# A change to a kernel

A Trainium2 kernel in raw Bass. Each change is traced through the code before it is run; then its result is given, and at the end why.

## The inputs

From the reference program:

~~~python
D_MODEL = 1024
BATCH = 1
SEQ = 256
DEPTH = 1
CHUNK = 64
EPS = 1e-6
GLA_HEADS = 4
GLA_DK = 128
GLA_DV = 128
GLA_LOWRANK = 16
GLA_TAU = 16.0
GLA_QK = GLA_HEADS * GLA_DK
GLA_V = GLA_HEADS * GLA_DV
SGU_GROUPS = 4
SGU_GROUP_DIM = 128
SGU_BLOCK = 128
SGU_W = SGU_GROUPS * SGU_GROUP_DIM
PEER_HEADS = 8
PEER_DKEY = 256
PEER_NKEYS = 128
PEER_TOPK = 16
PEER_EXPERTS = PEER_NKEYS * PEER_NKEYS
PEER_TOKEN_BLOCK = 128
IN_COLS = (GLA_QK, GLA_QK, GLA_V, GLA_V, GLA_LOWRANK, SGU_W, SGU_W, D_MODEL, D_MODEL)
IN_WIDTH = sum(IN_COLS)
ATTN_HEADS = 8
ATTN_QK_DIM = 32
ATTN_V_DIM = 2 * ATTN_QK_DIM
ATTN_WIDTH = ATTN_HEADS * ATTN_V_DIM
Q_BLOCK = 128
SSM_HEADS = 16
SSM_HEAD_DIM = 64
SSM_WIDTH = SSM_HEADS * SSM_HEAD_DIM
SSM_GROUPS = 2
SSM_HEADS_PER_GROUP = SSM_HEADS // SSM_GROUPS
SSM_STATE = 128
CONV_WIDTH = 4
CHUNK_2 = 128
MIX_WIDTH = ATTN_WIDTH + SSM_WIDTH
D_FF = 2816
Q_COLS = ATTN_HEADS * 2 * ATTN_QK_DIM
K_COLS = ATTN_HEADS * 2 * ATTN_QK_DIM
def setup_inputs(seed=0):
    out = dict(first_inputs(seed))
    for name, value in second_inputs(seed + 1).items():
        if name != "x":
            out[name + "_2"] = value
    return out
def setup_inputs(seed=0):
    import zlib
    import numpy as np
    out = dict(_drawn_inputs(seed))
    spreads = {}
    factors = {'gla_norm_g': 7.925,
     'sgu_ln_g': 11.824,
     'sgu_ln_b': 11.82,
     'sgu_b': 8.311,
     'lambda_q1_2': 8.0,
     'lambda_k1_2': 6.248,
     'lambda_k2_2': 45.925,
     'attn_subln_g_2': 3.068,
     'conv_b_2': 3.429,
     'ffn2_post_g_2': 3.571,
     'norm2_g': 2.829}
    for name, (base, spread) in spreads.items():
        noise = np.random.default_rng([zlib.crc32(name.encode()), seed]).standard_normal(out[name].shape)
        drawn = base * np.exp(spread * noise) if base else spread * noise
        out[name] = __import__('jax').numpy.asarray(drawn.astype(out[name].dtype))
    for name, factor in factors.items():
        out[name] = (out[name] * factor).astype(out[name].dtype)
    return out
~~~

## The kernel

This version passes the check below. Parts that the changes do not touch are left out, as marked.

~~~python
import math
from contextlib import ExitStack
import concourse.bass as bass
from concourse import mybir
P = 128
T, D = 256, 1024
NT, NK = T // P, D // P
RING = 3
PART = 1024
ITEM = 2 * PART
NBUF = 3
EPS = 1e-6
# ... lines 13 to 15 left out
SPARSE = 96
# ... lines 17 to 31 left out
SSM_H, SSM_G, SSM_P = 16, 2, 64
XC = 12
CONVW = 4
# ... lines 35 to 49 left out
S_MIX = S_FFA + 3 * NF
S_XB, S_AQ, S_AK, S_AV, S_ZZ = (S_MIX + 4 * n for n in (0, 3, 4, 5, 6))
# ... lines 52 to 64 left out
def _part(main=None, other=None):
    global _parts, _counted
    if main is None and other is None:
# ... lines 68 to 132 left out
_use(("cum", "act"), *[(f"ss{i}", "act") for i in range(4)], ("cb", "dve"))
_by_feature("ak0", "ak1", "dve", "dve")
_use(*[(f"ss{i}", "act") for i in range(4, 8)])
for _r in range(4):
    _use(*[(f"at{i}", "dve") for i in range(4 * _r, 4 * _r + 4)])
# ... lines 138 to 151 left out
MAIN_AT = {name: i for i, (name, _) in enumerate(MAIN)}
# ... lines 153 to 179 left out
for _name, _k in TSTAGES:
    for _j in range(_k):
        _i = T_AT[_name] + _j
        if _name in FOUR_BANKS:
            T_BANK.append((6, 7, 4, 5)[(_j + 2 * (_name == "yb")) % 4])
        elif _name == "ffa":
            T_BANK.append(_j)
        elif _name == "ext":
            T_BANK.append((4, 5, 0, 1)[_j])
        else:
            T_BANK.append(SSM_BANKS[_j] if _name == "ssm" else 6 + _i % 2)
STREAMS = {"n1": (0, "norm1"), "ya": (0, "gla"), "yb": (4, None), "mg": (0, None), "n2": (0, "norm2"),
           "ffa": (0, "ffa"), "mix": (0, "mix"), "att": (0, "subln"), "ssm": (0, "ssm"), "ffb": (0, "ffb")}
STREAM_AT, _n = {}, 0
for _name, _k in TSTAGES:
    if _name in STREAMS:
        STREAM_AT[_name] = _n
        _n += _k
def reader_of(stage, j):
    return {"pt": 1, "ext": 0}.get(stage, (T_AT[stage] + j) % 2)
def reads_upto(i, who):
    return sum(1 for _, e in MAIN[:i + 1] if e == who)
def program(nc, x, panels1, experts, peer_u, peer_v, ffa, panels2, ffb, cols, conv_cols, w_low, w_gate_up, w_sgu, k12,
            w_dt, row_ln, row_post, row_small, row_lam, out):
    f32 = mybir.dt.float32
    u32 = mybir.dt.uint32
    ALU = mybir.AluOpType
    ACT = mybir.ActivationFunctionType
    AX = mybir.AxisListType.X
    f32r = mybir.dt.float32r
    bf16 = mybir.dt.bfloat16
    ctx = ExitStack()
    with ctx:
        def sb(name, shape, dt=f32):
            return ctx.enter_context(nc.sbuf_tensor(name, shape, dt))
        def sem(name):
            return ctx.enter_context(nc.semaphore(name))
        raw = sb("raw", [P, RING, ITEM])
        weights_at = nc.sbuf_base
        whi = sb("whi", [P, NBUF, PART], f32r)
# ... lines 220 to 225 stand in the diff
        XT = sb("XT", [P, NK, 2, T], f32r)
        xt_plain = nc.alloc_sbuf_tensor_at("xt_plain", [P, 2 * NK * T], f32, offset=xt_at)
        XTh, XTl = XT[:, :, 0, :], XT[:, :, 1, :]
        HAh, HAl = sb("HAh", [P, 2, T], f32r), sb("HAl", [P, 2, T], f32r)
        sel = sb("sel", [P, 3, T])
        i1T, i2T, gT = sel[:, 0], sel[:, 1], sel[:, 2]
        ident = sb("ident", [P, P])
        C = sb("C", [P, NCOLS + 2])
        small = sb("small", [P, 24])
        nst = small[:, 0:20].rearrange("p (a n) -> p a n", a=2)
        warm = [small[:, 20 + n:21 + n] for n in range(4)] + [C[:, NCOLS:NCOLS + 1]]
        eps = C[:, NCOLS + 1:NCOLS + 2]
        ps = ctx.enter_context(nc.psum_tensor("ps", [P, 8, 512], f32))
        hst = arena[:, P * T - 64:].rearrange("p (a b n) -> p a b n", a=2, b=2)
        def col(name, k=0):
            a, n = COLS[name]
            k = k % n if n == 1 else k
            assert k < n
            return C[:, a + k:a + k + 1]
        class Cut:
            def __init__(self, at=0):
                self.at = at
            def __call__(self, *dims):
                n = math.prod(dims)
                v = arena[:, self.at:self.at + n]
                self.at += n
                assert self.at <= P * T - 64, self.at
                if len(dims) == 2:
                    v = v.rearrange("p (a b) -> p a b", a=dims[0])
                if len(dims) == 3:
                    v = v.rearrange("p (a b c) -> p a b c", a=dims[0], b=dims[1])
                return v
        QP_AT = 2 * D
        CONST_AT = 28096
        TAIL_AT = 29440
        WORK_AT = P * TD
        cut = Cut()
        XN = cut(NT, D)
        Kk, V, R, SU, SV = (cut(NT, 512) for _ in range(5))
        GA, GB = cut(NT, D), cut(NT, D)
        L, ZA, O, OSQ = (cut(NT, 512) for _ in range(4))
# ... lines 267 to 271 left out
        cut = Cut(QP_AT)
        QP = cut(16, T)
        cut = Cut(CONST_AT)
# ... lines 275 to 281 left out
        assert cut.at <= TAIL_AT
        G = Cut()(P, TD)
        cut = Cut(WORK_AT)
        XF = cut(NK, TD)
        XROWS = Cut(cut.at)(3, D)
# ... lines 287 to 290 left out
        IOTA = cut(P)
        PST = cut(NT, PEER_H)
        assert cut.at <= CONST_AT
        SEL = Cut(WORK_AT + NK * TD + D + 2 * 16 * P)(SPARSE)
        OT = Cut(WORK_AT + NK * TD + 3 * D)(NK, T)
        cut = Cut(CONST_AT)
        IDF, GS = cut(16, TOPK), cut(NT, P)
        IA, IB = cut(P), cut(P)
        CIA = cut(P).bitcast(u32)
        assert cut.at <= CONST_AT + P + 512 + T
        cut = Cut(TAIL_AT)
        BEST = cut(NT, P)
        CI = cut(NT, P).bitcast(u32)
        CAND = cut(2, 256)
        I1S, I2S = cut(NT, P), cut(NT, P)
        HS, AS = cut(PICKS), cut(PICKS)
        ROWS = cut(PICKS).bitcast(u32)
        GATES = Cut(TAIL_AT)(PICKS)
        DG = Cut(cut.at)(NT, P)
        PICK = cut(TOPK * P // 2).bitcast(bf16).rearrange("p (j n) -> p j n", j=TOPK)
        cut = Cut()
        XN2 = cut(NT, D)
        XRAW = cut(XC, T + CONVW - 1)
        XBC = cut(XC, T)
        Z = cut(NT, D)
        AQ, AK = cut(4, T), cut(4, T)
        AV = cut(NT, 512)
        XS, XD = cut(NT, D), cut(NT, D)
        PR = cut(4, 4, 384)
        AOUT = cut(NT, 512)
        YOFF = cut(D)
        BM = cut(2, P)
        CB = cut(4, P)
        MLE, MGT = cut(P), cut(P)
        DB = cut(384)
        WD = cut(NK, SSM_H)
        DT, DU, AD = cut(NT, SSM_H), cut(NT, SSM_H), cut(NT, SSM_H)
        ECUM = cut(3, SSM_H)
        SMALL = cut(3, SSM_H)
        LAM = cut(4, AT_D)
        LS = cut(8)
# ... lines 332 to 344 stand in the diff
        ASQ = prf[:, 3072:4096].rearrange("p (t n) -> p t n", t=NT)
        SSQ = Z
        HID, HAf = sel[:, 0:2], sel[:, 2]
        RSB, RSB2 = YOFF[:, 0:T], prf[:, 0:T]
        SQUARES = [Z, Cut(at_aout - 13312)(NT, D)]
        FG = XBC.rearrange("p c t -> p (c t)")[:, 0:D]
        ONE1 = [xt_plain[:, PART * b:PART * b + PART].rearrange("p (j c) -> p j c", j=ONES) for b in range(2)]
        ONE2 = xt_plain[:, ITEM:2 * ITEM].rearrange("p (b j c) -> p b j c", b=2, j=ONES)
        GATHERED = [t[:, b, :] for t in (hi_plain, lo_plain) for b in range(NBUF)]
        slot_ready = [sem(f"slot_ready{s}") for s in range(RING)]
        part_hi, part_lo, part_used = sem("part_hi"), sem("part_lo"), sem("part_used")
        xt_hi, xt_lo = sem("xt_hi"), sem("xt_lo")
        x_in = [sem(f"x_in{tt}") for tt in range(NT)]
        cols_in, low_in, consts_in, rows_in = sem("cols_in"), sem("low_in"), sem("consts_in"), sem("rows_in")
        final_in, post_in, mix_in, out_done = sem("final_in"), sem("post_in"), sem("mix_in"), sem("out_done")
        pool_const, pool_const2 = sem("pool_const"), sem("pool_const2")
        dve_step, act_step, dve_hidden = sem("dve_step"), sem("act_step"), sem("dve_hidden")
        main_done = sem("main_done")
        main_read = {"act": sem("main_read_act"), "dve": sem("main_read_dve")}
        t_done = sem("t_done")
        t_read = [sem("t_read_0"), sem("t_read_1")]
        norm_sq, norm_ms, norm_sd, norm_out = sem("norm_sq"), sem("norm_ms"), sem("norm_sd"), sem("norm_out")
        x_new, x_half, x_piece = sem("x_new"), sem("x_half"), sem("x_piece")
        yf_ready, rs_ready, rs_spread = sem("yf_ready"), sem("rs_ready"), sem("rs_spread")
        gla_abs, gla_ln, gla_l, gla_e = sem("gla_abs"), sem("gla_ln"), sem("gla_l"), sem("gla_e")
        gla_kd, gla_state = sem("gla_kd"), sem("gla_state")
        head_ms, head_sd = sem("head_ms"), sem("head_sd")
        ya_ready, vn_ready, yb_ready, merged, masked = (sem("ya_ready"), sem("vn_ready"), sem("yb_ready"),
                                                        sem("merged"), sem("masked"))
        top_shift, top_exp, sel_ready = sem("top_shift"), sem("top_exp"), sem("sel_ready")
        xf_ready, row_in, rows_ready = sem("xf_ready"), sem("row_in"), sem("rows_ready")
        xrow_ready, xrows_ready, sel_made = sem("xrow_ready"), sem("xrows_ready"), sem("sel_made")
        row_here = [sem(f"row_here{s}") for s in range(BUFS)]
        row_used, row_gelu, dots_done = sem("row_used"), sem("row_gelu"), sem("dots_done")
        turned_first, turned_second, tails_moved = sem("turned_first"), sem("turned_second"), sem("tails_moved")
        hot_ready, one_ready, one_scaled = sem("hot_ready"), sem("one_ready"), sem("one_scaled")
        beside_ones, beside_done = sem("beside_ones"), sem("beside_done")
        gate_mm, gate_out, gate_mul = sem("gate_mm"), sem("gate_out"), sem("gate_mul")
        gate_sum = sem("gate_sum")
        h_done, gelu_done, a_used = sem("h_done"), sem("gelu_done"), sem("a_used")
        small_split = sem("small_split")
        gu_done, silu_done, fa_ready, fa_used = sem("gu_done"), sem("silu_done"), sem("fa_ready"), sem("fa_used")
        fa_first = sem("fa_first")
        dt_abs, dt_ln, ad_ready = sem("dt_abs"), sem("dt_ln"), sem("ad_ready")
# ... lines 389 to 391 left out
        ta_ready, xd_ready, xds_ready, att_sq = sem("ta_ready"), sem("xd_ready"), sem("xds_ready"), sem("att_sq")
        w_ready, ssm_gated, ssm_sq, ssm_y = sem("w_ready"), sem("ssm_gated"), sem("ssm_sq"), sem("ssm_y")
        def bank(name):
            return ps[:, MAIN_BANK[MAIN_AT[name]]]
        def claim(pe, name):
            i = before_in(MAIN_BANK, MAIN_AT[name])
            if i is not None:
# ... lines 399 to 409 left out
        def t_claim(pe, stage, j):
            i = before_in(T_BANK, T_AT[stage] + j)
            if i is not None:
# ... lines 413 to 455 left out
        def rest_part(eng, p):
            eng.wait_ge(part_hi, p + 1)
            eng.tensor_tensor(low_weights(p), half(item_of(p), p % 2), whi[:, buf(p), :].bitcast(f32),
                              ALU.subtract).then_inc(part_lo, 1)
        block = ctx.enter_context(nc.Block())
        @block.sync
        def _(sp):
# ... lines 463 to 477 left out
            def load(item, src):
                before = before_in(ITEM_SLOT, item)
                if before is not None:
# ... lines 481 to 497 left out
            sp.dma_start(FG, row_post[0:1, :].broadcast_to([P, D])).then_inc(final_in, 16)
# ... lines 499 to 507 left out
        def _(pool):
# ... lines 509 to 518 left out
            pool.affine_select(out=MDEC, in_=MDEC, compare_op=ALU.is_gt, fill=0.0, base=0,
                               pattern=[[-1, P]], channel_multiplier=1).then_inc(pool_const, 1)
            pool.wait_ge(pool_const, 8)
            pool.affine_select(out=MDEC[:, 0:CH], in_=MDEC[:, 0:CH], compare_op=ALU.is_ge, fill=0.0, base=CH - 1,
                               pattern=[[0, CH]], channel_multiplier=-1).then_inc(pool_const, 1)
            pool.affine_select(out=C2[:, 0:1], in_=C2[:, 0:1], compare_op=ALU.is_ge, fill=0.0, base=CH - 1,
                               pattern=[[0, 1]], channel_multiplier=-1).then_inc(pool_const, 1)
            pool.affine_select(out=C2[:, 1:2], in_=C2[:, 1:2], compare_op=ALU.is_ge, fill=0.0, base=-CH,
                               pattern=[[0, 1]], channel_multiplier=1).then_inc(pool_const, 1)
            pool.wait_ge(rows_in, 16 * 3)
            for g in range(4):
                pool.affine_select(out=WS[:, g, 0:CH], in_=WS[:, g, 0:CH], compare_op=ALU.is_ge, fill=0.0,
                                   base=CH - 1, pattern=[[0, CH]], channel_multiplier=-1).then_inc(masked, 1)
            pool.wait_ge(merged, 4)
            pool.wait_ge(part_lo, S_WQ + 2)
            for p in range(S_WQ + 2, S_EXP):
                rest_part(pool, p)
            pool.wait_ge(main_done, MAIN_AT["sc7"] + 1)
            pool.memset(G[:, FIRST:FIRST + BESIDE, :], 1.0).then_inc(beside_ones, 1)
            pool.wait_ge(rows_ready, 1)
            for n in range(2 * PICKS):
                if n >= BUFS:
                    pool.wait_ge(row_used, n - BUFS + 1)
                pool.indirect_dma_start(
                    out=GATHERED[n % BUFS], out_offset=None, in_=(peer_u, peer_v)[n // PICKS][:, :],
                    in_offset=bass.IndirectOffsetOnAxis(ap=ROWS[:, n % PICKS:n % PICKS + 1], axis=0))\
                    .then_inc(row_here[n % BUFS], 16)
            pool.wait_ge(x_new, 2)
            pool.memset(MLE, 1.0).then_inc(pool_const2, 1)
            pool.memset(MGT, 1.0).then_inc(pool_const2, 1)
            pool.memset(XRAW[:, :, 0:CONVW - 1], 0.0).then_inc(pool_const2, 1)
            pool.iota(DB[:, 0:P], pattern=[[1, P]], base=0, channel_multiplier=-1,
                      allow_small_or_imprecise_dtypes=True).then_inc(pool_const2, 1)
            pool.iota(DB[:, P:384], pattern=[[1, T]], base=-P, channel_multiplier=-1,
                      allow_small_or_imprecise_dtypes=True).then_inc(pool_const2, 1)
            pool.wait_ge(pool_const2, 5)
            pool.affine_select(out=MLE, in_=MLE, compare_op=ALU.is_ge, fill=0.0, base=0,
                               pattern=[[1, P]], channel_multiplier=-1).then_inc(pool_const2, 1)
            pool.affine_select(out=MGT, in_=MGT, compare_op=ALU.is_gt, fill=0.0, base=0,
                               pattern=[[-1, P]], channel_multiplier=1).then_inc(pool_const2, 1)
            pool.affine_select(out=DB[:, 0:P], in_=DB[:, 0:P], compare_op=ALU.is_ge, fill=-1e32, base=0,
# ... lines 560 to 565 stand in the diff
                for _ in range(n):
                    pe.matmul(out[:, 0:P], ident[:, :], ident[:, :], start=True, stop=True)
            def transposes(stage, srcs, norm=None, waits=None, pieces=None, scales=None, pairs=None, keep={}):
                for j in pairs or range((len(srcs) + 3) // 4):
                    t_claim(pe, stage, j)
                    keep_busy(t_bank(stage, j), keep.get(j, 0))
                    if waits is not None:
                        pe.wait_ge(*waits(j))
                    four = list(enumerate(srcs[4 * j:4 * j + 4]))
                    for n, (q, s) in enumerate(four[0::2] + four[1::2]):
                        if norm is not None and j == 0 and n in (0, 2):
                            pe.wait_ge(norm_out, 2 * norm + n // 2 + 1)
                        if pieces is not None and j % 2 == 0 and n in (0, 2):
                            pieces(j + n // 2)
                        if scales is None:
                            last = pe.transpose(t_bank(stage, j)[:, P * q:P * q + P], s, ident[:, :])
                        else:
                            last = pe.matmul(t_bank(stage, j)[:, P * q:P * q + P], s, scales[:, q % 2, :], start=True,
                                             stop=True)
                    last.then_inc(t_done, 1)
            def tile_transposes(stage, src, arrive, scales=None, order=range(NT), keep={}):
                pairs = dict(TSTAGES)[stage]
                for j in range(pairs):
                    t_claim(pe, stage, j)
                for tt in order:
                    for j in range(pairs):
                        keep_busy(t_bank(stage, pairs - 1 if (tt, j) == (1, 2) else 0)[:, P:2 * P], keep.get((tt, j), 0))
                        arrive(tt, j // 2)
                        for q in range(2):
                            c = slice(P * (2 * q + tt), P * (2 * q + tt) + P)
                            k = 2 * j + q
                            if scales is None:
                                last = pe.transpose(t_bank(stage, j)[:, c], src[:, tt, P * k:P * k + P], ident[:, :])
                            else:
                                last = pe.matmul(t_bank(stage, j)[:, c], src[:, tt, P * k:P * k + P], scales[:, tt, :],
                                                 start=True, stop=True)
                        if tt == order[-1]:
                            last.then_inc(t_done, 1)
            def tiles(src, n):
                return [src[:, tt, P * k:P * k + P] for k in range(n) for tt in range(NT)]
            def products(out, stationary, moving, w_moving, start, stop):
                (xh, xl, x3), (wh, wl) = (stationary, moving) if w_moving else (moving, stationary)
                for n, (w, x) in enumerate(((wh, xh), (wh, xl), (wl, x3))):
# ... lines 609 to 665 left out
            def wide_panel(names, p, chunks, start=True, order=range(4), claims=False, ends=True, acts=stream_acts):
                for n, k in enumerate(chunks):
# ... lines 668 to 707 left out
            def spread_scales(i, out):
                for tt in range(NT):
                    last = pe.matmul(out[:, P * tt:P * tt + P], nst[:, i % 2, 8 + tt:9 + tt].broadcast_to([P, P]),
# ... lines 711 to 757 left out
            for tt in range(NT):
                for j, name in enumerate((f"oe{tt}", f"oo{tt}")):
# ... lines 760 to 866 left out
            for c in range(P):
# ... lines 868 to 870 left out
                for k in range(NK):
                    at = T * (k % 2) + SPARSE
                    last = pe.matmul(t_bank("ffa", k // 2)[:, at:at + TD], w[:, P * k:P * k + P], G[:, c, :], start=False,
# ... lines 874 to 896 left out
            def feed_forward(s0, base, outs, between=None):
# ... lines 898 to 901 left out
                def gate_up(f, p, lo, b, wait_bank=True, spread=False, between=None):
# ... lines 903 to 912 left out
                    if between is not None:
# ... lines 914 to 956 left out
            turn_back(1)
            keep_busy(ps[:, 6], 2)
            new_stream("ffa")
            feed_forward(S_FFA, 0, [f"fa{i}" for i in range(4)], between=lambda: (turn_back(2), turn_back(3)))
            tile_transposes("mix", X, lambda tt, hf: pe.wait_ge(x_piece, 2 * tt + hf + 1), keep=PIECES)
            new_stream("mix")
            pe.wait_ge(small_split, 2)
            claim(pe, "dt")
            keep_busy(bank("dt"), 5)
            for k in range(NK):
                chunk_in(k)
                c = slice(SSM_H * k, SSM_H * k + P)
                last = products(bank("dt")[:, 0:T], (HAh[:, 0, c], HAl[:, 0, c]),
                                (XTh[:, k], XTl[:, k], XTh[:, k]), False, k == 0, k == NK - 1)
            last.then_inc(main_done, 1)
            claim(pe, "xb0")
            claim(pe, "xb2")
            for c in range(2):
                pe.wait_ge(part_lo, S_XB + c + 1)
                u_part(bank("xb0")[:, T * c:T * c + T], S_XB + c).then_inc(main_done if c else part_used, 1)
                if c == 0:
                    pe.wait_ge(rs_ready, 3)
                    spread_scales(1, bank("xb2"))
            read_out(pe, "dt")
            t_claim(pe, "dtt", 0)
            for tt in range(NT):
                last = pe.transpose(t_bank("dtt", 0)[:, SSM_H * tt:SSM_H * tt + SSM_H],
                                    DTT[0:SSM_H, P * tt:P * tt + P], ident[0:SSM_H, 0:SSM_H])
            last.then_inc(t_done, 1)
            for j in range(1, 6):
                by_feature([f"xb{j}"], S_XB + 2 * j)
            by_feature(["aq0", "aq1"], S_AQ)
            transposes("xs", [XBC[:, k, P * tt:P * tt + P] for k in range(8) for tt in range(NT)],
                       waits=lambda j: (conv_silu, j + 1))
            pe.wait_ge(conv_silu, 5)
            transposes("bm", [XBC[:, 8 + g, 0:P] for g in range(2)])
            pe.wait_ge(ad_ready, 1)
            pe.wait_ge(pool_const2, 9)
            claim(pe, "cum")
            for n, (m, c) in enumerate(((MLE, 0), (MLE, 1), (MGT, 0))):
# ... lines 997 to 1008 stand in the diff
            claim(pe, "cb")
            for c in range(2):
                for g in range(2):
                    last = pe.matmul(bank("cb")[:, P * (2 * c + g):P * (2 * c + g) + P],
                                     XBC[:, 8 + g, P * c:P * c + P], XBC[:, 10 + g, P * c:P * c + P], start=True,
                                     stop=True)
            last.then_inc(main_done, 1)
            by_feature(["ak0", "ak1"], S_AK)
            between_tokens(1)
            read_out(pe, "ak1")
            for i in range(16):
                r, g = i // 4, i % 4
                claim(pe, f"at{i}")
                rows = slice(AT_D * g, AT_D * g + AT_D)
                pe.matmul(bank(f"at{i}")[:, 0:P], AQ[rows, r, 0:P], AK[rows, r, 0:P], start=True, stop=True)
                pe.matmul(bank(f"at{i}")[:, P:384], AQ[rows, r, P:T], AK[rows, r, :], start=True,
                          stop=True).then_inc(main_done, 1)
                if g == 3:
                    token_part(["av0", "av1"], S_AV, r)
            def within_tokens(c):
                pe.wait_ge(w_ready, 2 * c + 2)
                pe.wait_ge(xd_ready, c + 1)
                for g in range(2):
                    name = f"yd{2 * c + g}"
                    claim(pe, name)
                    for j in range(8):
                        h = 8 * g + j
                        last = pe.matmul(bank(name)[:, SSM_P * j:SSM_P * j + SSM_P], W[c][:, h, :],
                                         XD[:, c, SSM_P * h:SSM_P * h + SSM_P], start=True, stop=True)
                    last.then_inc(main_done, 1)
            by_token(["zz0", "zz1"], S_ZZ)
            within_tokens(0)
            pe.wait_ge(xds_ready, 1)
            for g in range(2):
                claim(pe, f"st{g}")
                pe.matmul(bank(f"st{g}"), BM[:, g, :], XDS[:, 512 * g:512 * g + 512], start=True,
                          stop=True).then_inc(main_done, 1)
            read_out(pe, "av1")
            probabilities = [PR[:, h // 2, 2 * (h % 2), P * j:P * j + P] for h in range(AT_H) for j in range(3)]
            normalised = lambda j: (att_a, (4 * j + 3) // 6 + 1)
# ... lines 1049 to 1082 left out
        def _(act):
            steps = [0]
            parts = [0]
            def split_to(p):
                for q in range(parts[0], p + 1):
                    round_part(act, q)
                parts[0] = max(parts[0], p + 1)
# ... lines 1090 to 1103 left out
            def link(ins):
                steps[0] += 1
                ins.then_inc(act_step, 1)
                act.wait_ge(act_step, steps[0])
# ... lines 1108 to 1112 left out
            def norm_squares(i, parts, arrive=None):
                squares = (XN if i == 0 else SQUARES[i % 2]).rearrange("p t d -> p (t d)")
                for n, part in enumerate(parts):
                    if arrive:
                        arrive[n]()
                    w = part.shape[-1]
                    act.activation(squares[:, w * n:w * n + w], part, ACT.Square,
# ... lines 1120 to 1134 left out
            def tile_stats(i, parts, arrive):
                squares = SQUARES[i % 2].rearrange("p t d -> p (t d)")
                for n, part in enumerate(parts):
                    arrive[n]()
                    act.activation(squares[:, 512 * n:512 * n + 512], part, ACT.Square,
# ... lines 1140 to 1148 left out
            def turned(stage, pairs, dst, gain=None):
                for j in t_mine(1, stage, pairs):
                    turned_pair(stage, j)
                    for q in range(2):
                        k = 2 * j + q
                        last = act.activation(dst[:, k, :], t_bank(stage, j)[:, T * q:T * q + T], ACT.Copy,
                                              scale=1.0 if gain is None else gain(k))
# ... lines 1156 to 1174 left out
            act.dma_start(LNG, row_ln[0:1, :].broadcast_to([P, 512])).then_inc(rows_in, 16)
            act.dma_start(LNB, row_ln[1:2, :].broadcast_to([P, 512])).then_inc(rows_in, 16)
# ... lines 1177 to 1226 left out
            act.dma_start(XROWS[:, 0, :], row_post[4:5, :].broadcast_to([P, D])).then_inc(row_in, 16)
# ... lines 1228 to 1314 left out
            def mixing_loads():
                act.dma_start(PG, row_post[1:2, :].broadcast_to([P, D])).then_inc(post_in, 16)
                act.dma_start(WD, w_dt).then_inc(mix_in, 16)
                act.dma_start(CONV, conv_cols).then_inc(mix_in, 16)
                act.dma_start(SMALL, row_small.rearrange("(o a) n -> o a n", o=1).broadcast_to([P, 3, SSM_H]))\
                   .then_inc(mix_in, 16)
                act.dma_start(LAM, row_lam.rearrange("(o a) n -> o a n", o=1).broadcast_to([P, 4, AT_D]))\
                   .then_inc(mix_in, 16)
            def feed_forward(s0, base):
# ... lines 1324 to 1332 left out
                if base:
                    act.dma_start(PG, row_post[3:4, :].broadcast_to([P, D])).then_inc(post_in, 16)
# ... lines 1335 to 1371 left out
            act.dma_start(PG, row_post[2:3, :].broadcast_to([P, D])).then_inc(post_in, 16)
            def conv_first(j):
                split_to(S_XB + 2 * j + 4)
                read_out(act, f"xb{j}")
                for c in range(2 * j, 2 * j + 2):
                    last = act.activation(XBC[:, c, :], XRAW[:, c, CONVW - 1:], ACT.Identity,
                                          scale=CONV[:, c, CONVW - 1:CONVW], bias=CONV[:, c, CONVW:CONVW + 1])
# ... lines 1379 to 1399 left out
            split_to(S_AQ + 3)
# ... lines 1401 to 1407 left out
            read_done(act.activation(ECUM, b[:, 0:3 * SSM_H].rearrange("p (a h) -> p a h", a=3), ACT.Exp))
            def decays(c):
                for q in range(4):
                    b = take(f"ss{4 * c + q}")
# ... lines 1412 to 1418 left out
            for r in range(4):
                split_to(S_AV + r + 2 + max(r - 1, 0))
                act.wait_ge(att_max, r + 1)
                for i in range(4 * r, 4 * r + 4):
                    g = i % 4
                    for tt, seg in enumerate((slice(0, P), slice(P, 384))):
# ... lines 1425 to 1478 left out
        def _(dve):
            steps = [0]
            parts = [0]
            def split_to(p):
                for q in range(parts[0], p + 1):
                    if not pooled(q):
                        rest_part(dve, q)
                parts[0] = max(parts[0], p + 1)
# ... lines 1487 to 1500 left out
            def link(ins):
                steps[0] += 1
                ins.then_inc(dve_step, 1)
                dve.wait_ge(dve_step, steps[0])
# ... lines 1505 to 1555 left out
            def turned(stage, pairs, dst, gain=None):
                for j in t_mine(0, stage, pairs):
                    turned_pair(stage, j)
                    for q in range(2):
                        k = 2 * j + q
                        src = t_bank(stage, j)[:, T * q:T * q + T]
                        if gain is None:
# ... lines 1563 to 1566 left out
            def stream_lo(stage, pairs=None):
                c0, gain = STREAMS[stage]
                for j in pairs or range(dict(TSTAGES)[stage]):
                    turned_pair(stage, j)
                    dve.wait_ge(xt_hi, STREAM_AT[stage] + j + 1)
                    for q in range(2):
# ... lines 1573 to 1576 left out
                        last = dve.scalar_tensor_tensor(lo, t_bank(stage, j)[:, T * q:T * q + T],
                                                        col(gain, k) if gain else 1.0, hi.bitcast(f32), ALU.mult,
                                                        ALU.subtract)
                    last.then_inc(xt_lo, 1)
            def small_parts(src, n):
                w = src.rearrange("p k c -> p (k c)").unsqueeze(1).broadcast_to([P, n, P])
                hi, lo = (part[:, 0, 0:P * n].rearrange("p (a c) -> p a c", a=n) for part in (HAh, HAl))
                link(dve.tensor_copy(hi, w))
                dve.tensor_tensor(lo, w, hi.bitcast(f32), ALU.subtract).then_inc(small_split, 1)
# ... lines 1586 to 1598 left out
            for j in range(2):
                b = take(f"q{j}")
                read_done(dve.scalar_tensor_tensor(QT[:, 2 * j:2 * j + 2, :], b.rearrange("p (c t) -> p c t", c=2),
                                                   float(P) ** -0.5, RSB1.unsqueeze(1).broadcast_to([P, 2, T]),
# ... lines 1603 to 1609 left out
            for name, dst in (("k", Kk), ("v", V)):
                for tt in range(NT):
                    if name == "k" and tt == 0:
                        split_to(6)
                        dve.wait_ge(gla_ln, 1)
                        dve.tensor_tensor(L, L, ZA, ALU.subtract).then_inc(gla_l, 1)
# ... lines 1616 to 1633 left out
            for tt in range(NT):
                for j, name in enumerate((f"oe{tt}", f"oo{tt}")):
# ... lines 1636 to 1649 left out
            for tt in range(NT):
                ins = dve.tensor_scalar(SV[:, tt, :], SV[:, tt, :], MV[:, tt, 0:1], rs[:, tt:tt + 1], ALU.subtract,
# ... lines 1652 to 1654 left out
            link(dve.tensor_tensor(SV, SV, LNG.unsqueeze(1).broadcast_to([P, NT, 512]), ALU.mult))
            dve.tensor_tensor(SV, SV, LNB.unsqueeze(1).broadcast_to([P, NT, 512]), ALU.add).then_inc(vn_ready, 1)
# ... lines 1657 to 1664 left out
            link(dve.tensor_tensor(o8, o8, rs.unsqueeze(2).broadcast_to([P, 8, P]), ALU.mult))
# ... lines 1666 to 1767 left out
            def top_heads(i, tt):
# ... lines 1769 to 1772 left out
                for n, h in enumerate(heads):
                    ins = dve.tensor_tensor(CAND[:, n, :].rearrange("p (a b) -> p a b", a=TOPK),
                                            VAL[:, tt, 2 * h, :].unsqueeze(2).broadcast_to(sq),
                                            VAL[:, tt, 2 * h + 1, :].unsqueeze(1).broadcast_to(sq), ALU.add)
# ... lines 1777 to 1780 left out
            def picks(tt):
# ... lines 1782 to 1787 left out
                for side, (rank, dst) in enumerate(((IA, I1S), (IB, I2S))):
                    rank = rank.rearrange("p (h k) -> p h k", h=PEER_H)
                    idf = IDF.rearrange("p (h s) k -> p h s k", s=2)[:, :, side, :]
                    for j in range(TOPK):
                        ins = dve.scalar_tensor_tensor(PICK[:, j, :].rearrange("p (n k) -> p n k", k=TOPK), rank, float(j),
                                                       idf[:, :, j:j + 1].broadcast_to(ranks3), ALU.is_equal, ALU.mult)
# ... lines 1794 to 1802 left out
            for m in range(3):
                part = slice(32 * m, 32 * m + 32)
                ins = dve.scalar_tensor_tensor(ROWS[SPARSE:P, part], first[part, SPARSE:P], float(NKEYS), second[part, SPARSE:P],
# ... lines 1806 to 1812 left out
            dve.tensor_tensor(gs, best, best[:, :, 0:1].broadcast_to([P, NT * PEER_H, TOPK]), ALU.subtract)\
# ... lines 1814 to 1820 left out
            dve.tensor_tensor(gs, gs, pst.unsqueeze(2).broadcast_to([P, NT * PEER_H, TOPK]), ALU.mult)\
# ... lines 1822 to 1825 left out
            for m in range(3):
                part = slice(32 * m, 32 * m + 32)
                dve.tensor_copy(GATES[SPARSE:P, part], gates[part, SPARSE:P])
# ... lines 1829 to 1842 left out
            def hots(out, idx, g, n):
                shape = [P, n, P]
                t = SPARSE + g * ONES
                return dve.tensor_tensor(out, IOTA.unsqueeze(1).broadcast_to(shape),
                                         idx[:, t:t + n].unsqueeze(2).broadcast_to(shape), ALU.is_equal)
# ... lines 1848 to 1907 left out
            def feed_forward(s0, base):
# ... lines 1909 to 1932 left out
                def up_parts(f, b, wait_used=True, copied=5):
# ... lines 1934 to 1938 left out
                    dve.tensor_tensor(HAl[:, b, :], HAf, HAh[:, b, :].bitcast(f32), ALU.subtract)\
# ... lines 1940 to 1946 left out
                def last_times_up(f, b):
# ... lines 1948 to 1954 left out
                    dve.tensor_tensor(HAl[:, b, first], HAf[:, first], HAh[:, b, first].bitcast(f32), ALU.subtract)\
# ... lines 1956 to 1958 left out
                    dve.tensor_tensor(HAl[:, b, second], HAf[:, second], HAh[:, b, second].bitcast(f32), ALU.subtract)\
# ... lines 1960 to 1976 left out
                if not base:
                    for tt, done in enumerate((x_half, x_new)):
# ... lines 1979 to 1984 left out
                with dve.Fori(1, NF // 2 - 2, 1) as i:
                    for s in range(2):
                        f, p = i * 2 + s, s0 + 2 + 3 * s
                        for j in range(3):
                            q = p + j
                            dve.wait_ge(part_hi, f * 3 + (s0 + 3 + j))
                            dve.tensor_tensor(wlo[:, buf(q), :], half(item_of(q), q % 2),
                                              whi[:, buf(q), :].bitcast(f32), ALU.subtract).then_inc(part_lo, 1)
# ... lines 1993 to 2025 left out
            norm_root(5)
            dve.sem_inc(rs_ready, 1)
            split_to(S_XB + 2)
            dve.wait_ge(rs_spread, 3)
            link(dve.tensor_copy(RSB2, bank("xb2")[:, 0:T]))
            dve.wait_ge(mix_in, 16 * 4)
            b = take("dt")
            read_done(dve.tensor_tensor(DTT[0:SSM_H, :], b[0:SSM_H, 0:T], RSB2[0:SSM_H, :], ALU.mult))
            turned_pair("dtt", 0)
            link(dve.tensor_tensor(DT, t_bank("dtt", 0)[:, 0:2 * SSM_H].rearrange("p (t h) -> p t h", t=NT),
                                   SMALL[:, 0, :].unsqueeze(1).broadcast_to([P, NT, SSM_H]), ALU.add))
            dve.sem_inc(t_read[T_AT["dtt"] % 2], 1)
            dve.scalar_tensor_tensor(DU, DT, -1.0, DT, ALU.mult, ALU.max).then_inc(dt_abs, 1)
            link(dve.tensor_scalar(DT, DT, 0.0, None, ALU.max))
            lam = LAM.rearrange("p (a b) n -> p a b n", a=2)
            link(dve.tensor_tensor(lam[:, :, 0, :], lam[:, :, 0, :], lam[:, :, 1, :], ALU.mult))
            dve.tensor_reduce(LS[:, 0:2], lam[:, :, 0, :], AX, ALU.add).then_inc(lam_sum, 1)
            two = RSB2.unsqueeze(1).broadcast_to([P, 2, T])
            def conv_rows(j):
                b = take(f"xb{j}")
                read_done(dve.tensor_tensor(XRAW[:, 2 * j:2 * j + 2, CONVW - 1:], b.rearrange("p (c t) -> p c t", c=2),
                                            two, ALU.mult))
                split_to(S_XB + 2 * j + 4)
            def conv(j):
                read_out(dve, f"xb{j}")
                dve.wait_ge(conv_begun, j + 1)
                for w in range(CONVW - 1):
                    for c in range(2 * j, 2 * j + 2):
                        ins = dve.scalar_tensor_tensor(XBC[:, c, :], XRAW[:, c, w:w + T], CONV[:, c, w:w + 1],
                                                       XBC[:, c, :], ALU.mult, ALU.add)
                    if w < CONVW - 2:
                        link(ins)
                ins.then_inc(conv_out, 1)
            dve.wait_ge(pool_const2, 9)
            conv_rows(0)
            conv(0)
            split_to(S_XB + 5)
            conv_rows(1)
            conv(1)
            split_to(S_XB + 7)
            dve.wait_ge(dt_ln, 1)
# ... lines 2067 to 2073 stand in the diff
            for j in range(2, 6):
# ... lines 2075 to 2084 stand in the diff
                    read_done(dve.scalar_tensor_tensor(dst[:, 2 * j:2 * j + 2, :], b.rearrange("p (c t) -> p c t", c=2),
                                                       scale, two, ALU.mult, ALU.mult))
            def weights(c):
                after(f"ss{4 * c + 3}")
                for g in range(2):
                    w = W[c][:, 8 * g:8 * g + 8, :]
                    dve.tensor_tensor(w, w, CB[:, 2 * c + g, :].unsqueeze(1).broadcast_to([P, 8, P]), ALU.mult)\
                       .then_inc(w_ready, 1)
            def by_head(t):
                return t.rearrange("p (h n) -> p h n", h=SSM_H)
            def over_head(t):
                return t.unsqueeze(2).broadcast_to([P, SSM_H, SSM_P])
            heads("aq", AQ, float(AT_D) ** -0.5)
            after("cum")
            for c in range(2):
                dve.tensor_tensor(by_head(XD[:, c, :]), by_head(XS[:, c, :]), over_head(DT[:, c, :]), ALU.mult)\
                   .then_inc(xd_ready, 1)
            dve.wait_ge(pool_const2, 9)
            b = take("cb")
            read_done(dve.tensor_tensor(CB, b.rearrange("p (a l) -> p a l", a=4),
                                        MLE.unsqueeze(1).broadcast_to([P, 4, P]), ALU.mult))
            after("cb")
            weights(0)
            for c in range(2):
                ins = dve.tensor_tensor(by_head(XSKIP[:, c, :]), by_head(XS[:, c, :]), over_head(SMALL[:, 2, :]), ALU.mult)
                if c == 0:
                    split_to(S_AK + 2)
            link(ins)
            heads("ak", AK, 1.0)
            pr = PR.rearrange("p r g n -> p (r g) n")
            split_to(S_AV + 1)
            for r in range(4):
                for i in range(4 * r, 4 * r + 4):
                    g = i % 4
                    h = 2 * r + g // 2
                    dve.wait_ge(main_done, MAIN_AT[f"at{i}"] + 1)
                    b = bank(f"at{i}")
                    read_done(dve.scalar_tensor_tensor(PR[:, r, g, :], DB, 2.0 ** (-8.0 * (h + 1) / AT_H), b[:, 0:384],
                                                       ALU.mult, ALU.add))
                if r == 3:
                    split_to(S_AV + 5)
                read_out(dve, f"at{4 * r + 3}")
# ... lines 2127 to 2130 left out
            def normalise(r):
# ... lines 2132 to 2137 left out
                for i in (4 * r + 1, 4 * r + 3):
                    for tt, seg in enumerate(segs):
# ... lines 2140 to 2142 left out
                for i in (4 * r, 4 * r + 2):
                    for tt, seg in enumerate(segs):
# ... lines 2145 to 2161 left out
            for g in range(2):
                b = arrived(dve, f"yo{g}")
                e = ECUM[:, 1, 8 * g:8 * g + 8].unsqueeze(2).broadcast_to([P, 8, SSM_P])
# ... lines 2165 to 2177 left out
            for tt in range(NT):
                b = take(f"ao{tt}")
                ins = dve.tensor_tensor(AOUT[:, tt, :].rearrange("p (h v) -> p h v", h=AT_H),
                                        b.rearrange("p (h v) -> p h v", h=AT_H),
                                        rs[:, 8 * tt:8 * tt + 8].unsqueeze(2).broadcast_to([P, AT_H, AT_V]), ALU.mult)
# ... lines 2183 to 2208 left out
def kernel(**inputs):
# ... lines 2210 to 2233 left out
    def ffn(n):
# ... lines 2235 to 2237 left out
        steps = np.concatenate([gu[1:-3], down[:-4]], axis=1).reshape(-1, P, PART)
        return items(np.concatenate([gu[0], steps, gu[-3:].reshape(-1, P, PART), down[-4:, 0]]))
# ... lines 2240 to 2248 left out
    conv_cols = np.concatenate([a["conv_w_2"][0].reshape(CONVW, XC, P).transpose(2, 1, 0),
                                a["conv_b_2"][0].reshape(XC, P).T[:, :, None]], axis=2)
    arrays = {
# ... lines 2252 to 2258 left out
        "w_dt": w2[:, 4096:4112].reshape(NK, P, SSM_H).transpose(1, 0, 2),
# ... lines 2260 to 2273 left out
~~~

## The check

Each version is built for the chip and then run in the instruction-level simulator with its race detector on. The run must end, and the outputs must be finite and agree with the reference within bounds. A version can fail by a data race, a semaphore race, a deadlock, NaN or inf, wrong values, a read of memory that it has not written, or a refusal by the build. The simulator fills memory that was never written with NaN and refuses most reads of bytes that still belong to an earlier tile.

## Change 1, to the kernel above

~~~diff
--- before.py
+++ after.py
@@ -220,6 +220,7 @@
         wlo = sb("wlo", [P, NBUF, PART], f32r)
         hi_plain = nc.alloc_sbuf_tensor_at("hi_plain", [P, NBUF, PART], f32, offset=weights_at)
         lo_plain = nc.alloc_sbuf_tensor_at("lo_plain", [P, NBUF, PART], f32, offset=weights_at + 4 * NBUF * PART)
+        arena_at = nc.sbuf_base
         arena = sb("arena", [P, P * T])
         X = sb("X", [P, NT, D])
         xt_at = nc.sbuf_base
@@ -332,13 +333,24 @@
         AMAX, ASUM = cut(16, 2), cut(16, 2)
         PG = cut(D)
         SSTATE = cut(2, 512)
+        at_ta0 = cut.at
         TA0 = cut(SSM_H, P)
         CONV = cut(XC, CONVW + 1)
         DTT = cut(T)
+        ADH, ADL = cut(NT, SSM_H), cut(NT, SSM_H)
+        def rounded(name, n, at=None):
+            at = cut.at if at is None else at
+            cut.at = max(cut.at, at + n)
+            return nc.alloc_sbuf_tensor_at(name, [P, n], f32r, offset=arena_at + 4 * at)
+        adh = rounded("adh", NT * SSM_H, cut.at - 2 * NT * SSM_H)
+        after_gt = rounded("after_gt", P)
         prf = PR.rearrange("p a b c -> p (a b c)")
         AT = Cut(2048)(24, P)
         at_aout = 2048 + XC * (T + CONVW - 1) + XC * T + 2048 + 2048 + 1024 + 4096 + 6144
-        TA = [TA0, Cut(at_aout)(SSM_H, P)]
+        at_z = 2048 + XC * (T + CONVW - 1) + XC * T
+        at_pr = at_aout - 6144
+        TA = [[rounded(f"steps{c}{n}", SSM_H * P, at) for n, at in enumerate(ats)]
+              for c, ats in enumerate(((at_ta0, at_z), (at_aout, at_pr + 3072)))]
         W = [XN2.rearrange("p a b -> p (a b)").rearrange("p (h s) -> p h s", h=SSM_H), TA0]
         XDS = Cut(2048)(D)
         XSKIP = XBC[:, 0:8, :].rearrange("p c t -> p (c t)").rearrange("p (a d) -> p a d", a=NT)
@@ -560,6 +572,15 @@
                                pattern=[[-1, P]], channel_multiplier=1).then_inc(pool_const2, 1)
             pool.affine_select(out=DB[:, P:384], in_=DB[:, P:384], compare_op=ALU.is_ge, fill=-1e32, base=P,
                                pattern=[[-1, T]], channel_multiplier=1).then_inc(pool_const2, 1)
+            pool.wait_ge(pool_const2, 9)
+            pool.tensor_copy(after_gt[:, :], MGT).then_inc(pool_const2, 1)
+            pool.wait_ge(ad_ready, 1)
+            for c in range(2):
+                for part, steps in zip(TA[c], (ADH, ADL)):
+                    pool.tensor_tensor(part[:, :].rearrange("p (h l) -> p h l", h=SSM_H),
+                                       MLE.unsqueeze(1).broadcast_to([P, SSM_H, P]),
+                                       steps[:, c, :].unsqueeze(2).broadcast_to([P, SSM_H, P]), ALU.mult)\
+                        .then_inc(ta_ready, 1)
         @block.tensor
         def _(pe):
             def keep_busy(out, n):
@@ -997,12 +1018,13 @@
                 last = pe.matmul(bank("cum")[:, SSM_H * n:SSM_H * n + SSM_H], m, AD[:, c, :], start=True, stop=True)
             last.then_inc(main_done, 1)
             def between_tokens(c):
-                pe.wait_ge(ta_ready, c + 1)
+                pe.wait_ge(pool_const2, 10)
+                pe.wait_ge(ta_ready, 2 * c + 2)
                 for q in range(4):
                     claim(pe, f"ss{4 * c + q}")
-                    for j in range(4):
-                        last = pe.matmul(bank(f"ss{4 * c + q}")[:, P * j:P * j + P], TA[c][:, 4 * q + j, :], MLE,
-                                         start=True, stop=True)
+                    for n, part in enumerate(TA[c]):
+                        last = pe.matmul(bank(f"ss{4 * c + q}"), after_gt[:, :], part[:, 512 * q:512 * q + 512],
+                                         start=n == 0, stop=n == 1)
                     last.then_inc(main_done, 1)
             between_tokens(0)
             pe.wait_ge(conv_silu, 6)
@@ -2067,7 +2089,9 @@
             link(dve.tensor_tensor(DT, DT, DU, ALU.add))
             ins = dve.scalar_tensor_tensor(AD, DT, -1.0, SMALL[:, 1, :].unsqueeze(1).broadcast_to([P, NT, SSM_H]),
                                            ALU.mult, ALU.mult)
-            ins.then_inc(ad_ready, 1)
+            link(ins)
+            link(dve.tensor_copy(adh[:, :], AD.rearrange("p t h -> p (t h)")))
+            dve.tensor_tensor(ADL, AD, ADH, ALU.subtract).then_inc(ad_ready, 1)
             dve.wait_ge(lam_exp, 1)
             link(dve.tensor_tensor(LS[:, 4:5], LS[:, 3:4], LS[:, 2:3], ALU.subtract))
             link(dve.tensor_scalar(LS[:, 5:6], LS[:, 4:5], -LAMBDA_INIT, None, ALU.add))
@@ -2075,10 +2099,7 @@
                 conv_rows(j)
                 conv(j)
                 split_to(S_XB + 2 * j + 5)
-            for c in range(2):
-                split_to(S_AQ + 2 + c)
-                dve.tensor_tensor(TA[c], MGT.unsqueeze(1).broadcast_to([P, SSM_H, P]),
-                                  AD[:, c, :].unsqueeze(2).broadcast_to([P, SSM_H, P]), ALU.mult).then_inc(ta_ready, 1)
+            split_to(S_AQ + 3)
             def heads(name, dst, scale):
                 for j in range(2):
                     b = take(f"{name}{j}")
~~~

### Trace

1. Hunks in order.
   - 220: records `arena_at = nc.sbuf_base` just before `arena`.
   - 332: adds `ADH`, `ADL`, helper `rounded`, f32r tensors `adh`, `after_gt`, and four `steps{c}{n}` tensors replacing the two `TA` buffers.
   - 560 (Pool): a wait, a copy into `after_gt` (`pool_const2` to 10), a wait on `ad_ready`, and four products that raise `ta_ready`.
   - 997 (PE): `between_tokens` waits for 10 and for `2 * c + 2`, then runs two f32r matmuls per `ss` bank.
   - 2067 (DVE): `AD` is linked, then split into `adh` and `ADL`, which raises `ad_ready`.
   - 2075 (DVE): the `TA` products go; `split_to(S_AQ + 3)` stays.

2. Arena offsets in floats. `XN2` 0, `XRAW` 2048, `XBC` 5156, `Z` 8228, `AQ` 10276, `AK` 11300, `AV` 12324, `XS` 13348, `XD` 15396, `PR` 17444, `AOUT` 23588, `YOFF` 24612, `BM` 25636, `CB` 25892, `MLE` 26404, `MGT` 26532, `DB` 26660, `WD` 27044, `DT/DU/AD` 27172, `ECUM` 27268, `SMALL` 27316, `LAM` 27364, `LS` 27492, `AMAX/ASUM` 27500, `PG` 27564, `SSTATE` 28588, `TA0` 29612, `CONV` 31660, `DTT` 31720, `ADH` 31976, `ADL` 32008, end 32040. Then `after_gt` is 32040 to 32168. The limit P*T - 64 is 32704, where `hst` begins, so the growth fits even though `rounded` has no assert.

3. Does `adh` name the same bytes as `ADH`? Its offset is `cut.at - 2 * NT * SSM_H` = 32040 - 64 = 31976, with 32 elements: exactly `ADH`, not `ADL`. The byte offset `arena_at + 4 * at` follows the form of `weights_at`. The `max` leaves `cut.at` at 32040. Closed.

4. Aliases of the steps. `at_z` = 2048 + 3108 + 3072 = 8228 = `Z`. `at_aout` = 23588 = `AOUT`. `at_pr` = 17444, so `steps11` is 20516 to 22564, inside `PR` rows 2 and 3. `steps10` covers `AOUT` and `YOFF`, 23588 to 25636, as the old `TA[1]` did. `steps00` is `TA0`. None overlaps another, nor `RSB2` at 17444 to 17700, which `conv_rows` still reads while Pool writes.

5. Pool waits. The `pool_const2` increments are two memsets, the `XRAW` memset and two iotas (5), then four selects (9). The new `wait_ge(pool_const2, 9)` precedes the copy from `MGT`, whose increment makes 10. PE and DVE wait for 9 before the cum and mask work; can the tenth increment stand in for one of the nine? No, because it is issued only after nine were seen. The same wait also covers the later reads of `MLE` by Pool. The Trainium skill's "GPSIMD Engine Reference" warns that consecutive Pool instructions are no barrier between Q7 cores; here every read follows a semaphore wait and each core uses its own partitions anyway.

6. DVE chain. `link(ins)` finishes `AD`; `link(dve.tensor_copy(adh...))` finishes the rounded half; then `ADL = AD - ADH` raises `ad_ready`. Is the same-engine read of `ADH` protected? Yes, by the second `link`. The PE read of `AD` in `cum` waits for `ad_ready` 1, which now implies `AD`, `ADH` and `ADL`. `ad_ready` still has one increment.

7. Does Pool write too early over live data? It now writes right after `ad_ready`, before the convolutions of j = 2 to 5.
   - `Z`: `SQUARES[0]` is the scratch of even norms. `norm_root(5)` precedes `ad_ready` on DVE, and the odd norm uses 23588 - 13312 = 10276, which is `AQ`/`AK`. The even-norm squares came earlier and their statistics were consumed.
   - `YOFF`: `RSB` lies there. The mixing stage's printed scale is `two` from `RSB2`, so the printed rows after `ad_ready` do not read `RSB`.
   - `PR` rows 2 and 3: the mixing stage's printed writers are the `at8` onward reads, and `ASQ`, an attention square.
   - 29612 onward: the expert-selection tail buffers. Pool's own `x_new` 2 wait lies between that stage and these writes.
   - `after_gt` and `ADH`: inside the old `PICK` range 31264 to 32288, a selection-stage buffer, also before `x_new` 2.
   Closed on the printed lines.

8. Are the steps overwritten before PE reads them?
   - `steps00`: `W[1]` is `TA0`, written by ACT in `decays(1)` from `ss4`, whose matmuls follow `between_tokens(0)`. The `ss4` completion count implies all c = 0 matmuls ended, since the skill's "TensorE: Matmul & The Clock Gate" page states that MATMULs complete in program order.
   - `steps01`: `Z` is refilled from `zz0`/`zz1`, issued after both calls.
   - `steps11`: DVE writes `PR[:, 2]` only after `main_done` reaches `at8`, issued after `between_tokens(1)`.
   - `steps10`: `AOUT` and `YOFF` are filled from `ao` and `yo`, later still.
   Closed.

9. Semaphore `ta_ready`. Pool order is (c0,hi) 1, (c0,lo) 2, (c1,hi) 3, (c1,lo) 4. PE waits 2 for c = 0 and 4 for c = 1. All four come from one engine, whose queue the skill calls strict FIFO. Other waits on `ta_ready`, if any, would be in left-out lines; none is printed.

10. Deadlock? Pool needs only `ad_ready`, which DVE raises after `dt_ln`, before any `ss` dependence. PE reaches `between_tokens(0)` after cum, which already waited for `ad_ready`. Pool's printed program ends with these products, so nothing behind them is held. The removed DVE loop carried `split_to(S_AQ + 2)` and `split_to(S_AQ + 3)`; the single `split_to(S_AQ + 3)` covers both, since it runs every outstanding part in order. No cycle.

11. The mathematics. Old: out[m, n] = sum over p of (MGT[p,m] * AD[p,h]) * MLE[p,n]. New: sum of MGT[p,m] * (MLE[p,n] * AD[p,h]). Equal. At q = 0 columns 0:512 are heads 0 to 3; at q = 3 columns 1536:2048 are heads 12 to 15, matching `(h l)` and the former 4 * q + j at P * j.

12. PSUM. Each `ss` bank gets 512 fp32, one bank of 2 KiB. `start=n == 0` clears the bits and writes, and the second adds with `stop=n == 1`. No other group opens between them, as the claim precedes both. One completion increment sits on the second matmul.

13. Legality and precision. Both matmul operands are f32r. `steps` and `after_gt` are written through f32r names by Pool, as `rest_part(pool, p)` writes `wlo`. `adh` is written by a DVE copy into f32r, as `small_parts` does. Zero-one masks round exactly, `ADH` times one is exact, and only `ADL` is rounded again, leaving an error of second order. Pool touches SBUF only. Broadcast shapes are all [128, 16, 128]. Names `steps00` to `steps11` are distinct.

14. Weighing. Offsets, counts, order and algebra all close. The riskiest new access is Pool's early write of `steps01` over `Z` and `steps11` over `PR`; the wait on `ad_ready` closes the earlier side, and the issue of `at8` and `zz0` after `between_tokens(1)` closes the later side. What remains is a use of those ranges in left-out lines. The forecast is a pass.

Verdict before the run: it passes the check (chance of passing: 84 in 100).

### Result

The version was refused by the build.

~~~text
AssertionError: SBUF tensor steps00_54 offset=184112 not aligned to 32
  line 2292, in kernel: program(nc, *args, out)
  line 352, in program: TA = [[rounded(f"steps{c}{n}", SSM_H * P, at) for n, at in enumerate(ats)]
  line 344, in rounded: return nc.alloc_sbuf_tensor_at(name, [P, n], f32r, offset=arena_at + 4 * at)
~~~

## Trying a fix

The build refuses `steps00` because its byte offset, 184112, is no multiple of 32. It is `arena_at + 4 * at` with `at_ta0` = 29612, so `arena_at` is 65664, which is aligned; the float offset must therefore be a multiple of 8. `XRAW` has 3108 floats, and leaves every later base 4 past such a multiple until `CONV`'s 60 restore it. The new allocation line sets this off. `Z` 8228, `AOUT` 23588 and 20516 have the same slip; `adh` and `after_gt` do not. `TA0` needs padding, as does `ADH` after it. `Z` exactly fits its 2048 floats, so moving within it would touch `XBC` or `AQ`. `PR` has room after `RSB2`: 17704 and 20520. `steps10` moves down to 23584, into `PR`'s last four floats, sparing `BM`.

~~~diff
--- before.py
+++ after.py
@@ -334,8 +334,9 @@
         PG = cut(D)
         SSTATE = cut(2, 512)
-        at_ta0 = cut.at
+        at_ta0 = cut.at = (cut.at + 7) // 8 * 8
         TA0 = cut(SSM_H, P)
         CONV = cut(XC, CONVW + 1)
         DTT = cut(T)
+        cut.at = (cut.at + 7) // 8 * 8
         ADH, ADL = cut(NT, SSM_H), cut(NT, SSM_H)
         def rounded(name, n, at=None):
@@ -348,8 +349,7 @@
         AT = Cut(2048)(24, P)
         at_aout = 2048 + XC * (T + CONVW - 1) + XC * T + 2048 + 2048 + 1024 + 4096 + 6144
-        at_z = 2048 + XC * (T + CONVW - 1) + XC * T
         at_pr = at_aout - 6144
         TA = [[rounded(f"steps{c}{n}", SSM_H * P, at) for n, at in enumerate(ats)]
-              for c, ats in enumerate(((at_ta0, at_z), (at_aout, at_pr + 3072)))]
+              for c, ats in enumerate(((at_ta0, at_pr + T + 4), (at_aout - 4, at_pr + 3076)))]
         W = [XN2.rearrange("p a b -> p (a b)").rearrange("p (h s) -> p h s", h=SSM_H), TA0]
         XDS = Cut(2048)(D)
~~~

All six rounded tensors now start at multiples of 8 floats: 29616, 17704, 23584, 20520, 31984 and 32048. The arena ends at 32176, below 32704. The `PR` ranges clear `RSB2`, do not overlap, and are rewritten only after `at0`, issued behind both calls of `between_tokens`. The new risk is a left-out user of `PR` before `at0`. A race or build rule hidden by the refusal remains possible, in Pool's early writes or the f32r operands. Chance of passing: 77 in 100.

The patched version read memory that it had not written, or went out of bounds.

~~~text
RuntimeError: Attempt to read data for sbuf tensor arena (id: 11) accessed memory that's potentially conflicting with
  - adh_52 (line 345, 
~~~

### A second try, on top of the first

The first cause was right and its fault is gone: the build now accepts the offsets, and a fault that the refusal hid shows in the simulator. A read through `arena` meets bytes that belong to `adh_52`; the message is cut after "line 345", so the reading instruction is not named. The printed reader that fits is DVE's `dve.tensor_tensor(ADL, AD, ADH, ALU.subtract)`: `dve.tensor_copy(adh[:, :], ...)` has just written those 32 floats through `adh`, while `ADH` is a cut of `arena`. Pool's product with `steps` equal to `ADH` repeats the slip. Change 1's `ADH` cut set it off. Both reads must go through the tensor that wrote the bytes. Defining `ADH` as an f32 view of `adh` supplies that for both, and the cut still reserves the space.

~~~diff
--- before.py
+++ after.py
@@ -345,4 +345,5 @@
             return nc.alloc_sbuf_tensor_at(name, [P, n], f32r, offset=arena_at + 4 * at)
         adh = rounded("adh", NT * SSM_H, cut.at - 2 * NT * SSM_H)
+        ADH = adh[:, :].bitcast(f32).rearrange("p (t h) -> p t h", t=NT)
         after_gt = rounded("after_gt", P)
         prf = PR.rearrange("p a b c -> p (a b c)")
~~~

`ADH` keeps its shape, dtype and address, but both readers now name the tensor that DVE wrote, as `whi` is read back in `rest_part`. `after_gt` and the steps are written and read under their own names. The printed later uses of the step ranges, in `TA0`, `PR`, `AOUT` and `YOFF`, write through `arena` before reading. The risk left is a left-out reader of those ranges, or a race that the simulator had not yet reached. Chance of passing: 80 in 100.

The patched version passed the check.

The pass confirms both mends together: the moved bases satisfy the build, and reading `ADH` through `adh` ends the refused read. It was not run on a chip, and no run tested the moves alone without a later read fault. The first edit removes the misaligned bases. The second changes a name, not an address or a wait: the same instructions touch the same bytes in the same order, so it only satisfies the simulator's record of which tensor owns them. The last message does not name the reading instruction; that the reads of `ADH` were the refused ones follows from the one line that differs between the failing and the passing version. That nothing in the left-out lines uses the new `PR` ranges too early rests on the passing run, not on the printed code. The first edit costs 8 floats of padding and puts `steps01` in `PR` instead of `Z`; no wait is added.

## Why change 1 failed

The rule on the base comes from the build's message. The Trainium skill's SBUF page only asks that an operand start at a multiple of its element size. Before the change both `TA` buffers were views of `arena`, so their bases never met that test.

The second rule is the simulator's: it refuses most reads of bytes last written through one placed tensor when they are read through another that lies over them. A wait such as `link` orders the write and the read but does not change whose bytes they are.

On a chip. The build refuses this version, so no program exists and nothing reaches a chip.

The trace in hindsight. Step 3 went wrong twice. It closed the placement with "The byte offset `arena_at + 4 * at` follows the form of `weights_at`". That form places tensors at whole allocations: `weights_at` and `weights_at + 4 * NBUF * PART`, where 12288 is a multiple of 32. An arbitrary `cut.at` has no such property. It also took equal bytes for `adh` and `ADH` as enough, and did not ask through which tensor they are written and read.

Steps 2 and 4 already held the positions; a division by 8 floats would have separated the four bad tensors from the two good ones.

Step 6 asked whether the read of `ADH` is protected and answered with the second `link`, which settles only the order. Step 13, headed "Legality and precision", checked dtypes, shapes and names but neither base offsets nor the tensor behind each read. Step 14 then summed up that offsets "all close" and left only left-out lines as a risk.

Step 9 leaned on FIFO order for the count. The wait for 4 needs all four increments whatever their order, while the wait for 2 rests on each Q7 core taking the instructions in order and on completion needing all cores.

The recounted offsets of step 2, the algebra of step 11 and the bank sizes of step 12 stand. The patched version keeps the algebra and the banks, and moves some of the bases.

To carry over. When a change turns a view into its own tensor through `alloc_sbuf_tensor_at`, compute each byte offset modulo 32; over an arena of 4-byte elements with an aligned base, each position at which a tensor is placed must be a multiple of 8. A slice of an existing tensor is not put to that test. Then, for the simulator, follow each byte range from its last write to its reads: for most reads both must go through the same tensor, with a `bitcast` where the dtype differs.
